# A change to a kernel

A Trainium2 kernel in Tile for eight cores. Each change is traced through the code before it is run; then its result is given, and at the end why.

## The inputs

From the reference program:

~~~python
D_MODEL = 1024
BATCH = 1
SEQ = 1024
DEPTH = 1
SSD_EXPAND = 2
SSD_INNER = SSD_EXPAND * D_MODEL
SSD_HEAD_DIM = 64
SSD_HEADS = SSD_INNER // SSD_HEAD_DIM
SSD_GROUPS = 4
SSD_HEADS_PER_GROUP = SSD_HEADS // SSD_GROUPS
SSD_STATE = 128
SSD_CONV = 4
SSD_CHUNK = 128
SSD_CONV_DIM = SSD_INNER + 2 * SSD_GROUPS * SSD_STATE
POOL_WINDOWS = (2, 4, 8, 16)
POOL_GROUPS = len(POOL_WINDOWS)
POOL_WIDTH = D_MODEL
POOL_GROUP_DIM = POOL_WIDTH // POOL_GROUPS
FFN_HIDDEN = 2816
FFN_CONV = 3
N_BRANCHES = 2
N_MOD = 6
EPS = 1e-6
IN_WIDTH = SSD_INNER + SSD_CONV_DIM + SSD_HEADS + POOL_WIDTH + N_BRANCHES * D_MODEL
kernel_name = "hybrid_ssd_pool_convglu_adaln_block"
_first_inputs = setup_float32
_narrow_inputs = setup_float32
~~~

The reference program's inputs, by name, type and shape, before any split over the cores:

~~~text
x: bfloat16 [1, 1024, 1024]
c: bfloat16 [1, 1024]
w_ada: bfloat16 [1, 1024, 6144]
b_ada: bfloat16 [1, 6144]
g_norm1: bfloat16 [1, 1024]
w_in: bfloat16 [1, 1024, 8224]
ssd_conv_w: bfloat16 [1, 4, 3072]
ssd_conv_b: bfloat16 [1, 3072]
ssd_dt_bias: bfloat16 [1, 32]
ssd_a_log: bfloat16 [1, 32]
ssd_d: bfloat16 [1, 32]
g_ssd_norm: bfloat16 [1, 2048]
w_ssd_out: bfloat16 [1, 2048, 1024]
w_pool_grp: bfloat16 [1, 4, 256, 256]
pool_scale: bfloat16 [1, 1024]
w_pool_out: bfloat16 [1, 1024, 1024]
w_out: bfloat16 [1, 1024, 1024]
g_norm2: bfloat16 [1, 1024]
w_ffn_in: bfloat16 [1, 1024, 5632]
ffn_conv_w: bfloat16 [1, 3, 2816]
ffn_conv_b: bfloat16 [1, 2816]
w_ffn_out: bfloat16 [1, 2816, 1024]
g_final: bfloat16 [1024]
~~~

## The kernel

This version passes the check below. Parts that the changes do not touch are left out, as marked.

~~~python
from contextlib import ExitStack
import numpy as np
import ml_dtypes
import concourse.bass as bass
import concourse.tile as tile
from concourse.libnrt import ArmIdentity, get_dma_mask_from_physical
from concourse import mybir
BF = mybir.dt.bfloat16
F32 = mybir.dt.float32
ALU = mybir.AluOpType
ACTF = mybir.ActivationFunctionType
GROUPS = [list(range(8))]
EPS = 1e-6
NW = 31
def input_shard_spec():
    return {}
def _tables():
    i = np.arange(128)
    ident = np.eye(128, dtype=np.float32)
    tri = (i[:, None] <= i[None, :]).astype(np.float32)
    sel = np.zeros((128, 32), np.float32)
    for s in range(3):
        sel[s * 32 + np.arange(32), np.arange(32)] = 1.0
    consts = np.concatenate([ident, tri, sel], axis=1).astype(ml_dtypes.bfloat16)
    band = np.zeros((8, 128, 3, 128), np.float32)
    for r in range(8):
        w = 2 ** (r // 2 + 1)
        d = i[None, :] - i[:, None]
        inw = ((d >= 0) & (d < w)).astype(np.float32)
        cnt = np.minimum(i + 1, w).astype(np.float32)
        band[r, :, 0] = inw / cnt[None, :] - ident
        band[r, :, 1] = inw / w - ident
        dp = d + 128
        band[r, :, 2] = ((dp >= 0) & (dp < w)).astype(np.float32) / w
    return consts, band.reshape(8 * 128, 384).astype(ml_dtypes.bfloat16)
def kernel(tc: tile.TileContext, ins: dict, outs: list) -> None:
    nc = tc.nc
    V, S, T, G, Q = nc.vector, nc.scalar, nc.tensor, nc.gpsimd, nc.sync
# ... lines 39 to 45 left out
    def xchg(dst, src, pattern, repeat):
        with tc.collective(replica_groups=GROUPS, shared_outs=[dst], sems=1) as cc:
            (rs,) = cc.sems
            kw = {"repeat": pattern} if repeat else {"rearrange": pattern}
            inc = cc.remote_dma_broadcast_einops(dst, src, remote_sem=rs, **kw)
            cc.wait_inc(rs, inc, acquire=[dst])
            return cc.last_trigger
    def after(dma, trig):
        tc.add_manual_dep(
            dma.ins,
            trig.ins.name,
            mybir.DependencyInfo(mybir.DependencyClass.Sync, mybir.DependencyReason.DATA),
            reason="behind the exchange on the DMA engines",
        )
    def arms(engines):
        for arm in tc.SwitchCoreId(engines):
            mates = [ArmIdentity(int(arm) // 8 * 8 + j, n=512) for j in range(8)]
            yield arm, arm.logical % 8, {m.logical % 8: m.pa for m in mates}
    def order(later, first):
        tc.add_manual_dep(
            later.ins,
            first.ins.name,
            mybir.DependencyInfo(mybir.DependencyClass.NoSync, mybir.DependencyReason.DATA),
            reason="queue order",
        )
# ... lines 71 to 77 left out
    ):
        es1 = ExitStack()
        c1 = es1.enter_context(tc.sbuf_pool(name="c1", bufs=1))
        t1 = es1.enter_context(tc.sbuf_pool(name="t1", bufs=2))
        def wtile(shape, name, dt=BF):
            return wt.tile(shape, dt, name=name, tag="w")
        def psA(name="psa"):
            return pA.tile([128, 512], F32, name=name, tag="a")
        rot = [0]
        def psR(name):
            i = rot[0] % 7
            rot[0] += 1
            pool, tag = ((pA, "a"), (pB, "b"), (pA, "a"), (pC, "c"), (pA, "a"), (pB, "b"), (pC, "c"))[i]
            return pool.tile([128, 512], F32, name=name, tag=tag)
        wi = ins["w_in"][0].rearrange("(k p) n -> p k n", p=128)
        wada_v = ins["w_ada"][0].rearrange("(p k) n -> p k n", k=8)
        al32 = cs.tile([128, 32], BF, name="al32")
        S.dma_start(out=al32[:], in_=ins["ssd_a_log"][:, :].partition_broadcast(128))
        c_sb = cs.tile([128, 8], BF, name="c_sb")
        S.dma_start(out=c_sb[:], in_=ins["c"][0].rearrange("(p k) -> p k", k=8))
        xt = [wtile([128, 2, 1024], "xt%d" % q) for q in range(4)]
        def load_x(c):
            return Q.dma_start(out=xt[c // 2][:, c % 2, :], in_=ins["x"][0, 128 * c : 128 * c + 128, :])
# ... lines 101 to 104 left out
        bada0 = cs.tile([1, 256], BF, name="bada0")
# ... lines 106 to 108 left out
        consts = cs.tile([128, 288], BF, name="consts")
        G.dma_start(out=consts[:], in_=consts_d[:, :])
        rows0 = cs.tile([8, 128], BF, name="rows0")
        G.dma_start(out=rows0[:], in_=ins["g_norm1"][0].rearrange("(k c) -> k c", c=128))
        rows1 = cs.tile([32, 128], BF, name="rows1")
# ... lines 114 to 118 left out
            in_=cw[:, 0:2048].rearrange("k (r b c) -> k r b c", r=8, c=128)[:, bass.ds(pid, 1), :, :],
        )
        G.dma_start(
            out=rows1[8:12, :],
            in_=cw[:, 2048:3072].rearrange("k (g c) -> k g c", c=128)[:, bass.ds(par * 4 + grp, 1), :],
        )
        G.dma_start(out=rows1[16:18, :], in_=cb[0:2048].rearrange("(r b c) -> r b c", r=8, c=128)[bass.ds(pid, 1), :, :])
        G.dma_start(
            out=rows1[18:19, :], in_=cb[2048:3072].rearrange("(g c) -> g c", c=128)[bass.ds(par * 4 + grp, 1), :]
        )
        a32 = cs.tile([128, 32], F32, name="a32")
        ia = S.activation(a32[:], al32[:], ACTF.Exp)
        sc = cs.tile([128, 8], BF, name="sc")
        order(S.activation(sc[:], c_sb[:], ACTF.Silu), ia)
        ident = consts[:, 0:128]
        tri = cs.tile([128, 128], F32, name="tri")
        V.tensor_copy(tri[:], consts[:, 128:256])
        sel = consts[0:96, 256:288]
        ones_bf = cs.tile([128, 128], BF, name="ones_bf")
        V.memset(ones_bf[:], 1.0)
        tribig = cs.tile([128, 128], BF, name="tribig")
        V.tensor_scalar(out=tribig[:], in0=tri[:], scalar1=-1.0e30, scalar2=1.0e30, op0=ALU.mult, op1=ALU.add)
        ones_f = cs.tile([128, 128], F32, name="ones_f")
        V.memset(ones_f[:], 1.0)
        mhalf = cs.tile([128, 4], F32, name="mhalf")
        V.memset(mhalf[:], -0.5)
        eps_t = cs.tile([128, 1], F32, name="eps_t")
        V.memset(eps_t[:], EPS)
        i_snd = []
        def mod_part(parts, tag):
            ps = psA("mod")
            for j, (w, col, bt, bc_) in enumerate(parts):
                for k in range(8):
                    T.matmul(ps[:, j : j + 1], w[:, k, col : col + 128], sc[:, k : k + 1], start=(k == 0), stop=False)
                T.matmul(ps[:, j : j + 1], bt[0:1, bc_ : bc_ + 128], ones_bf[0:1, 0:1], start=False, stop=True)
            n = len(parts)
            snd = cs.tile([128, n], F32, name="msnd" + tag)
            i_snd.append(V.tensor_copy(snd[:], ps[:, 0:n]))
            rcv = cs.tile([128, 8, n], F32, name="mrcv" + tag)
            return snd, rcv
        msnd0, mrcv0 = mod_part([(wada0, 128 * j, bada0, 128 * j) for j in range(2)], "0")
        trig0 = xchg(mrcv0[:], msnd0[:], "R p f -> S p R f", True)
        mod0 = mrcv0[:].rearrange("p r f -> p (r f)")
        for c in range(4, 8):
# ... lines 163 to 165 left out
        wdt = c1.tile([128, 8, 4], BF, name="wdt")
# ... lines 167 to 170 left out
        band = c1.tile([128, 3, 128], BF, name="band")
# ... lines 172 to 175 left out
        bada1 = cs.tile([1, 512], BF, name="bada1")
# ... lines 177 to 180 left out
        Q.dma_start(out=wgt[:, :, 128:256], in_=wi[:, :, bass.ds(pid * 128 + 7200, 128)])
        Q.dma_start(out=wgt[:, :, 0:128], in_=wi[:, :, bass.ds(pid * 128 + 6176, 128)])
        uT = [wtile([128, 2, 1024], "uT%d" % q) for q in range(4)]
        x_own = cs.tile([128, 1024], BF, name="x_own")
        Q.dma_start(out=x_own[:], in_=ins["x"][0, bass.ds(pid * 128, 128), :])
        pr = psA("rowsT")
        T.matmul(pr[:, 0:8], rows0[:], consts[0:8, 0:8], start=True, stop=True)
        g1c = cs.tile([128, 8], F32, name="g1c")
        i_g1c = V.tensor_copy(g1c[:], pr[:, 0:8])
        i_msnd0 = i_snd[0]
        a1 = cs.tile([128, 8], F32, name="a1")
        V.scalar_tensor_tensor(out=a1[:], in0=mod0[:, 8:16], scalar=1.0, in1=g1c[:], op0=ALU.add, op1=ALU.mult)
        s1 = mod0[:, 0:8]
        def uT_k(k):
            return uT[k // 2][:, k % 2, :]
        ssq = cs.tile([128, 8], F32, name="ssq")
        rs1 = cs.tile([128, 8], F32, name="rs1")
        diag = c1.tile([128, 8, 128], BF, name="diag", tag="diag")
        snd2 = c1.tile([128, 8, 3, 128], BF, name="snd2")
        junk2 = snd2[:].rearrange("p a b l -> p (a b l)")
        def norm_sq(c, eng):
            src = xt[c // 2][:, c % 2, :]
            if eng == "a":
                return S.activation(junk2[:, 0:1024], src, ACTF.Square, accum_out=ssq[:, c : c + 1])
            return V.scalar_tensor_tensor(
                out=junk2[:, 1024:2048], in0=src, scalar=1.0, in1=src, op0=ALU.mult, op1=ALU.mult,
                accum_out=ssq[:, c : c + 1],
            )
        def norm_rs(c0, c1_):
            hs = slice(c0, c1_)
            ve = t1.tile([128, 4], F32, name="ve")
            n = c1_ - c0
            V.tensor_scalar(out=ve[:, 0:n], in0=ssq[:, hs], scalar1=1.0 / 1024, scalar2=EPS, op0=ALU.mult, op1=ALU.add)
            ip = G.tensor_tensor(out=rs1[:, hs], in0=ve[:, 0:n], in1=mhalf[:, 0:n], op=ALU.pow)
            for c in range(c0, c1_):
                idg = V.tensor_scalar(out=diag[:, c, :], in0=ident, scalar1=rs1[:, c : c + 1], scalar2=None, op0=ALU.mult)
            return ip, idg
        def make_uT(half):
            ev = {}
            for k in range(8):
                ps = psR("xT")
                for i in range(4):
                    c = 4 * half + i
                    T.matmul(
                        ps[:, 128 * i : 128 * i + 128],
                        xt[c // 2][:, c % 2, 128 * k : 128 * k + 128],
                        diag[:, c, :],
                        start=True,
                        stop=True,
                    )
                dst = uT_k(k)[:, 512 * half : 512 * half + 512]
                if k % 2 == 0:
                    ev["a"] = S.activation(dst, ps[:], ACTF.Identity, bias=s1[:, k : k + 1], scale=a1[:, k : k + 1])
                else:
                    ev["v"] = V.tensor_scalar(
                        out=dst, in0=ps[:], scalar1=a1[:, k : k + 1], scalar2=s1[:, k : k + 1], op0=ALU.mult, op1=ALU.add
                    )
            return ev
# ... lines 239 to 250 left out
        sd4 = cs.tile([128, 4], BF, name="sd4")
        lates.append(G.dma_start(out=sd4[:], in_=ins["ssd_d"][:, bass.ds(pid * 4, 4)].partition_broadcast(128)))
        db4 = cs.tile([128, 4], BF, name="db4")
        lates.append(G.dma_start(out=db4[:], in_=ins["ssd_dt_bias"][:, bass.ds(pid * 4, 4)].partition_broadcast(128)))
# ... lines 255 to 259 left out
        norm_rs(4, 8)
        pr1 = psA("rowsT1")
        T.matmul(pr1[:, 0:32], rows1[:], consts[0:32, 0:32], start=True, stop=True)
        colT = cs.tile([128, 32], F32, name="colT")
        V.tensor_copy(colT[:], pr1[:, 0:32])
        gcol = cs.tile([128, 2], BF, name="gcol")
        V.tensor_copy(gcol[:], colT[:, 20:22])
        T_last = [None]
        def proj(ps, w, col, half, k0=0, k1=8):
            first = None
            for k in range(k0, k1):
                i = T.matmul(
                    ps[:],
                    w[:, k, col : col + 128],
                    uT_k(k)[:, 512 * half : 512 * half + 512],
                    start=(k == 0),
                    stop=(k == 7),
                )
                first = first or i
            T_last[0] = i
            return first
        post = [c1.tile([128, 1024], BF, name="post%d" % q) for q in range(2)]
        bcp = c1.tile([128, 2, 1024], BF, name="bcp")
        post += [bcp[:, 0, :], bcp[:, 1, :]]
        def tapcol(blk, k):
            i = k * 2 + blk if blk < 2 else 8 + k
            return colT[:, i : i + 1]
# ... lines 287 to 289 left out
        def conv_pair(blks, half):
            o = 512 * half
            accs, raws = [], []
            for blk in blks:
                ps = psR("proj")
                w, col = ((wxs, 128 * blk) if blk < 2 else (wBC, 128 * (blk - 2)))
                prs.append((proj(ps, w, col, half), T_last[0]))
                rw = raw[blk // 2][:, blk % 2, :]
                S.copy(rw[:, o : 512 + o], ps[:])
                acc = t1.tile([128, 512], F32, name="acc")
                G.tensor_scalar(
                    out=acc[:], in0=rw[:, o : 512 + o], scalar1=tapcol(blk, 3), scalar2=colT[:, 16 + blk : 17 + blk], op0=ALU.mult, op1=ALU.add
                )
                accs.append(acc)
                raws.append(rw)
            for k in (2, 1, 0):
                d = 3 - k
                lo = d if half == 0 else 0
                for blk, rw, acc in zip(blks, raws, accs):
                    V.scalar_tensor_tensor(
                        out=acc[:, lo:512],
                        in0=rw[:, o + lo - d : o + 512 - d],
                        scalar=tapcol(blk, k),
                        in1=acc[:, lo:512],
                        op0=ALU.mult,
                        op1=ALU.add,
                    )
            for blk, acc in zip(blks, accs):
                dst = post[blk][:, o : o + 512] if blk < 2 else bcp[:, bass.ds(par, 1), o : o + 512]
                src = acc[:] if blk < 2 else acc[:].unsqueeze(1)
                silus.append(S.activation(dst, src, ACTF.Silu))
        dx = cs.tile([128, 8, 4], F32, name="dx")
        dt = cs.tile([128, 32], F32, name="dt")
        nda = cs.tile([128, 8, 4], F32, name="nda")
        nac = cs.tile([128, 64], F32, name="nac")
        etot = cs.tile([128, 32], F32, name="etot")
        dif = cs.tile([128, 32], F32, name="dif")
        dte = cs.tile([128, 32], F32, name="dte")
        spl = cs.tile([128, 3, 32], BF, name="spl")
        acT = cs.tile([96, 128], BF, name="acT")
        def dt_proj():
            ps = psA("dtp")
            for c in range(8):
                for k in range(8):
# ... lines 334 to 340 left out
            idx = V.tensor_tensor(
                out=dx[:],
                in0=ps[:, 0:32].rearrange("p (c h) -> p c h", h=4),
                in1=db4[:].unsqueeze(1).to_broadcast([128, 8, 4]),
                op=ALU.add,
            )
            na = cs.tile([128, 8, 4], F32, name="na")
            V.scalar_tensor_tensor(out=na[:], in0=dx[:], scalar=-1.0, in1=dx[:], op0=ALU.mult, op1=ALU.min)
            ex = cs.tile([128, 8, 4], F32, name="ex")
            S.activation(ex[:], na[:], ACTF.Exp)
            ln = cs.tile([128, 8, 4], F32, name="ln")
            i_ln.append(S.activation(ln[:], ex[:], ACTF.Ln, bias=1.0))
            return ln, idx
        def dt_rest(ln):
            V.scalar_tensor_tensor(
                out=dt[:].rearrange("p (c h) -> p c h", h=4), in0=dx[:], scalar=0.0, in1=ln[:], op0=ALU.max, op1=ALU.add
            )
            V.tensor_tensor(
                out=nda[:],
                in0=dt[:].rearrange("p (c h) -> p c h", h=4),
                in1=a32[:, bass.ds(V_pid * 4, 4)].unsqueeze(1).to_broadcast([128, 8, 4]),
                op=ALU.mult,
            )
        def dt_acum():
            nda2 = nda[:].rearrange("p c h -> p (c h)")
            ps2 = psA("acp")
            i_acp = T.matmul(ps2[:, 0:32], tri[:], nda2, start=True, stop=True)
            order(i_acp, i_zp[1])
            T.matmul(ps2[:, 32:64], ones_f[:], nda2, start=True, stop=True)
            V.tensor_copy(nac[:], ps2[:, 0:64])
            V.tensor_tensor(out=dif[:], in0=nac[:, 0:32], in1=nac[:, 32:64], op=ALU.subtract)
            V.tensor_copy(spl[:, 0, :], nac[:, 0:32])
            r1 = cs.tile([128, 32], F32, name="r1")
            V.tensor_tensor(out=r1[:], in0=nac[:, 0:32], in1=spl[:, 0, :], op=ALU.subtract)
            V.tensor_copy(spl[:, 1, :], r1[:])
            r2 = cs.tile([128, 32], F32, name="r2")
            V.tensor_tensor(out=r2[:], in0=r1[:], in1=spl[:, 1, :], op=ALU.subtract)
            V.tensor_copy(spl[:, 2, :], r2[:])
        def dt_split():
            ps3 = psA("act")
            T.matmul(ps3[0:96, 0:128], spl[:].rearrange("p a b -> p (a b)"), ident, start=True, stop=True)
            V.tensor_copy(acT[:], ps3[0:96, 0:128])
        V_pid = pid
# ... lines 384 to 387 left out
        i_bcp = silus[-1]
        with tc.collective(replica_groups=GROUPS, shared_outs=[bcp[:]], sems=1, alternate_barrier_sems=True) as cb2:
            for arm, rank, by_rank in arms([mybir.EngineType.Pool]):
                mask = get_dma_mask_from_physical(by_rank[rank].phys, by_rank[rank ^ 1].phys)
                cb2.remote_dma(
                    bcp[:, rank % 2, :],
                    bcp[:, rank % 2, :],
                    remote_sem=cb2.sems[0],
                    pid=by_rank[rank ^ 1].pnc,
                    routing_id=by_rank[rank ^ 1].rid,
                    dma_engine_mask=mask,
                )
                cb2.wait_inc(cb2.sems[0], mask.bit_count(), acquire=[bcp[:]])
        ln, idx = dt_proj()
        dd = c1.tile([128, 2, 128], BF, name="dd")
        dcol = cs.tile([128, 2], F32, name="dcol")
        for b in range(2):
            for h in range(2):
                i = V.tensor_copy(dcol[64 * h : 64 * h + 64, b : b + 1], sd4[64 * h : 64 * h + 64, 2 * b + h : 2 * b + h + 1])
                order(i, idx)
            V.tensor_scalar(out=dd[:, b, :], in0=ident, scalar1=dcol[:, b : b + 1], scalar2=None, op0=ALU.mult)
        dt_rest(ln)
        conv_pair((0, 1), 1)
        i_zp = []
        sz = c1.tile([128, 2, 1024], BF, name="sz")
        def z_block(b, half):
            ps = psR("proj")
            i = proj(ps, wz, 128 * b, half)
            order(i, prs[-1][1])
            i_zp.append(T_last[0])
            o = 512 * half
            silus.append(S.activation(sz[:, b, o : o + 512], ps[:], ACTF.Silu))
            order(silus[-1], i_ln[0])
        snd1 = c1.tile([128, 8, 2, 128], BF, name="snd1")
        rcv1 = cs.tile([128, 8, 2, 128], BF, name="rcv1")
        rcv2 = cs.tile([128, 8, 3, 128], BF, name="rcv2")
        snd3 = c1.tile([128, 8, 128], BF, name="snd3")
        rcv3 = cs.tile([128, 8, 128], BF, name="rcv3")
        st = cs.tile([128, 4, 64], F32, name="st")
        stb = [cs.tile([128, 4, 64], BF, name="stb%d" % q) for q in range(2)]
        def ssd_pre(half):
            o = 512 * half
            p1b = psA("tpB")[:].bitcast(BF)
            BT = t1.tile([128, 4, 128], BF, name="BT")
            for i in range(4):
                T.transpose(p1b[:, 128 * i : 128 * i + 128], post[2][:, o + 128 * i : o + 128 * i + 128], ident)
            S.copy(BT[:].rearrange("p a b -> p (a b)"), p1b[:, 0:512])
            p3 = psA("cb")
            for i in range(4):
                sl = slice(o + 128 * i, o + 128 * i + 128)
                T.matmul(p3[:, 128 * i : 128 * i + 128], post[2][:, sl], post[3][:, sl], start=True, stop=True)
            cbm = t1.tile([128, 4, 128], BF, name="cbm")
            V.tensor_copy(cbm[:].rearrange("p c l -> p (c l)"), p3[:])
            p2b = psA("tpX")[:].bitcast(BF)
            for i in range(4):
                for b in range(2):
                    T.transpose(
                        p2b[:, 256 * i + 128 * b : 256 * i + 128 * b + 128],
                        post[b][:, o + 128 * i : o + 128 * i + 128],
                        ident,
                    )
            xdt = t1.tile([128, 4, 4, 64], BF, name="xdt")
            V.tensor_tensor(
                out=xdt[:].rearrange("p c h q -> p (c h) q"),
                in0=p2b.rearrange("p (c q) -> p c q", q=64),
                in1=dt[:, 16 * half : 16 * half + 16].unsqueeze(2).to_broadcast([128, 16, 64]),
                op=ALU.mult,
            )
            xde = t1.tile([128, 4, 4, 64], BF, name="xde")
            return BT, xdt, xde, cbm
        def ssd_A(c, pre):
# ... lines 459 to 461 left out
            bc = pB.tile([128, 4, 128], F32, name="bc", tag="b")
            for h in range(4):
                T.matmul(
                    bc[:, h, :],
                    sel[:, 4 * c + h : 4 * c + h + 1].to_broadcast([96, 128]),
                    acT[:],
                    start=(h == 0),
                    stop=False,
                    skip_group_check=True,
                )
            Cp = None
            if c > 0:
                E = t1.tile([128, 4, 128], BF, name="E")
                S.activation(E[:], bc[:], ACTF.Exp, scale=-1.0)
                Cp = t1.tile([128, 4, 128], BF, name="Cp")
                G.tensor_tensor(
                    out=Cp[:], in0=E[:], in1=post[3][:, tok].unsqueeze(1).to_broadcast([128, 4, 128]), op=ALU.mult
                )
            i_mask = T.matmul(
                bc[:].rearrange("p h l -> p (h l)"),
                ident,
                tribig[:].unsqueeze(1).to_broadcast([128, 4, 128]),
                start=False,
                stop=True,
                skip_group_check=True,
            )
            dec = t1.tile([128, 4, 128], BF, name="dec")
            for h in range(4):
                i_dec = S.activation(
                    dec[:, h, :], bc[:, h, :], ACTF.Exp, bias=nac[:, 4 * c + h : 4 * c + h + 1], scale=-1.0
                )
                order(i_dec, exps[1])
            G.tensor_tensor(
                out=xde[:, i, :, :],
                in0=xdt[:, i, :, :],
                in1=dte[:, 4 * c : 4 * c + 4].unsqueeze(2).to_broadcast([128, 4, 64]),
                op=ALU.mult,
            )
            return dec, Cp, i_mask
        def ssd_M(c, pre, dec):
            M = t1.tile([128, 4, 128], BF, name="M")
            V.tensor_tensor(
                out=M[:], in0=dec[:], in1=pre[3][:, c % 4, :].unsqueeze(1).to_broadcast([128, 4, 128]), op=ALU.mult
            )
            return M
        def ssd_B(c, pre, M, Cp):
            BT, xdt, xde, cbm = pre
            i = c % 4
            tok = slice(128 * c, 128 * c + 128)
            yb = pC.tile([128, 512], F32, name="yb", tag="c")
            for b in range(2):
                T.matmul(
                    yb[:, 128 * b : 128 * b + 128], dd[:, b, :], post[b][:, tok], start=True, stop=False,
                    skip_group_check=True,
                )
                for hh in range(2):
                    h = 2 * b + hh
                    T.matmul(
                        yb[64 * hh : 64 * hh + 64, 128 * b : 128 * b + 128],
                        xdt[:, i, h, :],
                        M[:, h, :],
                        start=False,
                        stop=(c == 0),
                        skip_group_check=True,
                    )
                    if c > 0:
                        last = T.matmul(
                            yb[64 * hh : 64 * hh + 64, 128 * b : 128 * b + 128],
                            stb[(c - 1) % 2][:, h, :],
                            Cp[:, h, :],
                            start=False,
                            stop=True,
                            skip_group_check=True,
                        )
            if c < 7:
                sp = pD.tile([128, 512], F32, name="sp", tag="d")
                T.matmul(
                    sp[:, 0:256], BT[:, i, :], xde[:, i, :, :].rearrange("p h q -> p (h q)"), start=True, stop=True
                )
                spv = sp[:, 0:256].rearrange("p (h q) -> p h q", q=64)
                if c == 0:
                    V.tensor_copy(st[:], spv)
                else:
                    for h in range(4):
                        V.scalar_tensor_tensor(
                            out=st[:, h, :],
                            in0=st[:, h, :],
                            scalar=etot[:, 4 * c + h : 4 * c + h + 1],
                            in1=spv[:, h, :],
                            op0=ALU.mult,
                            op1=ALU.add,
                        )
                G.tensor_copy(stb[c % 2][:], st[:])
            yz = t1.tile([128, 2, 128], BF, name="yz")
            V.tensor_tensor(
                out=yz[:], in0=yb[:, 0:256].rearrange("p (b l) -> p b l", l=128), in1=sz[:, :, tok], op=ALU.mult
            )
            sq = t1.tile([128, 2, 128], BF, name="sq")
            V.tensor_tensor(out=sq[:], in0=yz[:], in1=yz[:], op=ALU.mult)
            i_s2 = V.tensor_tensor(
                out=snd2[:, c, 0:2, :], in0=yz[:], in1=gcol[:].unsqueeze(2).to_broadcast([128, 2, 128]), op=ALU.mult
            )
            return yb, sq, i_s2
        def ssd_C(c, yb, sq, _):
            for b in range(2):
                last = T.matmul(yb[:, 256:384], ones_bf[:], sq[:, b, :], start=(b == 0), stop=(b == 1))
            S.copy(snd2[:, c, 2, :], yb[:, 256:384])
            return last
        ptok = c1.tile([128, 8, 128], BF, name="ptok", tag="diag")
        def gate_units(q, half, dst, behind=None):
            hold = {}
            def first():
                hold["ps"] = psA("gate")
                i0 = proj(hold["ps"], wgt, 128 * q, half, 0, 4)
                if behind is not None:
                    order(i0, behind)
            def second():
                proj(hold["ps"], wgt, 128 * q, half, 4, 8)
                S.activation(
                    dst[:, 4 * half : 4 * half + 4], hold["ps"][:].rearrange("p (c l) -> p c l", l=128), ACTF.Tanh, scale=0.5
                )
            return [first, second]
        def ptok_units(half):
            hold = {}
            def part(i0):
                if i0 == 0:
                    hold["ps"] = psA("ptok")
                ps = hold["ps"]
                for i in range(i0, i0 + 2):
# ... lines 591 to 599 left out
                if i0 == 2:
                    S.copy(ptok[:, 4 * half : 4 * half + 4, :], ps[:].rearrange("p (c l) -> p c l", l=128))
            return [lambda: part(0), lambda: part(2)]
        def band_unit(half):
            ps = psA("pool")
            for i in range(4):
                c = 4 * half + i
                T.matmul(
                    ps[:, 128 * i : 128 * i + 128], ptok[:, c, :], band[:, 0 if c == 0 else 1, :], start=True, stop=(c == 0)
                )
                if c > 0:
                    T.matmul(ps[:, 128 * i : 128 * i + 128], ptok[:, c - 1, :], band[:, 2, :], start=False, stop=True)
            V.tensor_copy(snd1[:, 4 * half : 4 * half + 4, 1, :], ps[:].rearrange("p (c l) -> p c l", l=128))
        units = ptok_units(0) + ptok_units(1)
# ... lines 614 to 616 left out
        def fill(n):
            for _ in range(n):
                if units:
                    units.pop(0)()
# ... lines 621 to 627 left out
        exps = [
            S.activation(etot[:], nac[:, 32:64], ACTF.Exp, scale=-1.0),
            S.activation(dte[:], dif[:], ACTF.Exp),
        ]
        for e in exps:
            for i in silus:
                order(e, i)
        msnd1, mrcv1 = mod_part([(wada1[j // 2], 128 * (j % 2), bada1, 128 * j) for j in range(4)], "1")
        trig1 = xchg(mrcv1[:], msnd1[:], "R p f -> S p R f", True)
        mod1 = mrcv1[:].rearrange("p r f -> p (r f)")
        esx = ExitStack()
        cx = esx.enter_context(tc.collective(replica_groups=GROUPS, shared_outs=[rcv1[:], rcv2[:], rcv3[:]], sems=3))
        st_A, st_B, i_bc = {}, {}, {}
        for c in range(8):
            dec, Cp, i_bc[c] = ssd_A(c, pre[c // 4])
            if c == 6:
                m16 = cs.tile([128, 32], BF, name="m16")
                i_m16 = V.tensor_copy(m16[:], mod1)
                prm = psA("modT")
                i_mt = T.matmul(prm[0:32, 0:128], m16[:], ident, start=True, stop=True)
                mrow = cs.tile([32, 128], BF, name="mrow")
                V.tensor_scalar(out=mrow[:], in0=prm[0:32, 0:128], scalar1=0.5, scalar2=None, op0=ALU.mult)
                order(i_mt, i_bc[5])
                order(i_m16, st_B[4][2])
            if c == 6:
                units += gate_units(0, 0, snd3, i_bc[6])
            fill(1)
            if c > 0:
                st_B[c - 1] = ssd_B(c - 1, pre[(c - 1) // 4], *st_A[c - 1])
            if c == 1:
                pre.append(ssd_pre(1))
            elif c != 3:
                fill(1)
            M = ssd_M(c, pre[c // 4], dec)
            st_A[c] = (M, Cp)
            if c > 1:
                ssd_C(c - 2, *st_B[c - 2])
        fill(99)
        inc1 = cx.remote_dma_broadcast_einops(rcv1[:], snd1[:], remote_sem=cx.sems[0], rearrange="R p S b l -> S p R b l")
        st_B[7] = ssd_B(7, pre[1], *st_A[7])
        ssd_C(6, *st_B[6])
        last7 = ssd_C(7, *st_B[7])
        inc2 = cx.remote_dma_broadcast_einops(rcv2[:], snd2[:], remote_sem=cx.sems[1], rearrange="R p S b l -> S p R b l")
        gates_d = nc.dram_tensor("gate_rows", [32, 128], BF)
        i_gd = Q.dma_start(out=gates_d[:, :], in_=mrow[:])
        after(i_gd, cx.last_trigger)
        gate1b = cs.tile([128, 1024], BF, name="gate1b")
        gate2b = cs.tile([128, 1024], BF, name="gate2b")
        for t, r in ((gate1b, 0), (gate2b, 24)):
            after(
                Q.dma_start(
                    out=t[:], in_=gates_d[r : r + 8, :].rearrange("(o r) c -> o (r c)", o=1).partition_broadcast(128)
                ),
                i_gd,
            )
        for u in gate_units(0, 1, snd3, last7):
            u()
        inc3 = cx.remote_dma_broadcast_einops(rcv3[:], snd3[:], remote_sem=cx.sems[2], rearrange="R p S l -> S p R l")
        trig3 = cx.last_trigger
        cx.wait_inc(cx.sems[0], inc1, acquire=[rcv1[:]])
        cx.wait_inc(cx.sems[1], inc2, acquire=[rcv2[:]])
        cx.wait_inc(cx.sems[2], inc3, acquire=[rcv3[:]])
        esx.close()
        wpg = wtile([128, 4, 2, 256], "wpg")
        after(Q.dma_start(out=wpg[:], in_=ins["w_pool_grp"][0].rearrange("g (i p) n -> p g i n", p=128)), i_bcp)
# ... lines 693 to 707 left out
        rows2 = cs.tile([128, 128], BF, name="rows2")
        rows3 = cs.tile([128, 128], BF, name="rows3")
# ... lines 710 to 713 left out
        after(Q.dma_start(out=rows2[66:88, :], in_=ins["ffn_conv_b"][0].rearrange("(i c) -> i c", c=128)), trig1)
        after(Q.dma_start(out=rows3[0:8, :], in_=ins["g_norm2"][0].rearrange("(k c) -> k c", c=128)), trig1)
        after(Q.dma_start(out=rows3[8:16, :], in_=ins["pool_scale"][0].rearrange("(k c) -> k c", c=128)), trig1)
# ... lines 717 to 725 left out
        es2 = ExitStack()
        c2 = es2.enter_context(tc.sbuf_pool(name="c2", bufs=1, reuse_waits="tile"))
        t2 = es2.enter_context(tc.sbuf_pool(name="t2", bufs=2, reuse_waits="tile"))
        gfin = c2.tile([128, 1024], BF, name="gfin")
        after(Q.dma_start(out=gfin[:], in_=ins["g_final"].rearrange("(o d) -> o d", o=1).partition_broadcast(128)), trig3)
        pr2 = psA("rowsT")
        T.matmul(pr2[:, 0:128], rows2[:], ident, start=True, stop=True)
        T.matmul(pr2[:, 128:256], rows3[:], ident, start=True, stop=True)
        fcol = cs.tile([128, 88], F32, name="fcol")
        V.tensor_copy(fcol[:], pr2[:, 0:88])
        g2col = cs.tile([128, 16], F32, name="g2col")
        V.tensor_copy(g2col[:], pr2[:, 128:144])
        psc = g2col[:, 8:16]
        a2 = cs.tile([128, 8], F32, name="a2")
        V.scalar_tensor_tensor(out=a2[:], in0=mod1[:, 16:24], scalar=1.0, in1=g2col[:, 0:8], op0=ALU.add, op1=ALU.mult)
        s2 = mod1[:, 8:16]
        pb = c2.tile([128, 8, 128], BF, name="pb")
        for half in range(2):
            ps = psA("pg")
            for jj in range(4):
                j = 4 * half + jj
# ... lines 747 to 755 left out
            V.tensor_tensor(
                out=pb[:, 4 * half : 4 * half + 4, :],
                in0=ps[:].rearrange("p (c l) -> p c l", l=128),
                in1=psc[:, 4 * half : 4 * half + 4].unsqueeze(2).to_broadcast([128, 4, 128]),
                op=ALU.mult,
            )
        mb_ = c2.tile([128, 22 * 128], BF, name="mb", tag="sA")
        mb = mb_[:, 0:2048].bitcast(F32).rearrange("p (a b) -> p a b", b=128)
        for half in range(2):
            ps = psA("yb2")
            for jj in range(4):
                j = 4 * half + jj
                for k in range(8):
                    T.matmul(
                        ps[:, 128 * jj : 128 * jj + 128],
                        wpo[k // 2][:, k % 2, 128 * j : 128 * j + 128],
                        pb[:, k, :],
                        start=(k == 0),
                        stop=(k == 7),
                    )
            V.scalar_tensor_tensor(
                out=mb[:, 4 * half : 4 * half + 4, :],
                in0=rcv1[:, 4 * half : 4 * half + 4, 0, :],
                scalar=1.0,
                in1=ps[:].rearrange("p (c l) -> p c l", l=128),
                op0=ALU.add,
                op1=ALU.mult,
            )
        vl = c2.tile([128, 8, 128], F32, name="vl", tag="sC")
        vs = vl[:, 0:4, :]
        rv = rcv2[:].rearrange("p (g t) b l -> p g t b l", t=2)
        V.tensor_tensor(out=vs, in0=rv[:, :, 0, 2, :], in1=rv[:, :, 1, 2, :], op=ALU.add)
        lnv = vl[:, 4:8, :]
        S.activation(lnv, vs, ACTF.Ln, bias=eps_t[:], scale=1.0 / 512)
        rsg = c2.tile([128, 4, 128], BF, name="rsg")
        S.activation(rsg[:], lnv, ACTF.Exp, scale=-0.5)
        yn_ = c2.tile([128, 22 * 128], BF, name="yn", tag="sB")
        yn = yn_[:, 0:2048].rearrange("p (a b) -> p a b", b=128)
        for g in range(4):
            i_yn = V.tensor_tensor(
                out=yn[:, 4 * g : 4 * g + 4, :].rearrange("p (r b) l -> p r b l", b=2),
                in0=rcv2[:, 2 * g : 2 * g + 2, 0:2, :],
                in1=rsg[:, g, :].unsqueeze(1).unsqueeze(1).to_broadcast([128, 2, 2, 128]),
                op=ALU.mult,
            )
        for q in range(4):
            i = V.tensor_tensor(
                out=wou[q][:], in0=wou[q][:], in1=gate1b[:].unsqueeze(1).to_broadcast([128, 2, 1024]), op=ALU.mult
            )
            order(i, i_yn)
        mT = c2.tile([128, 8, 128], BF, name="mT")
        for half in range(2):
            ps = psA("ya")
            for jj in range(4):
                j = 4 * half + jj
                for k in range(16):
                    T.matmul(
                        ps[:, 128 * jj : 128 * jj + 128],
                        wso[k // 2][:, k % 2, 128 * j : 128 * j + 128],
                        yn[:, k, :],
# ... lines 816 to 818 left out
            ga = t2.tile([128, 4, 128], F32, name="ga")
            V.scalar_tensor_tensor(
# ... lines 821 to 823 left out
                in1=ps[:].rearrange("p (c l) -> p c l", l=128),
                op0=ALU.add,
                op1=ALU.mult,
            )
            V.tensor_tensor(
                out=mT[:, 4 * half : 4 * half + 4, :], in0=ga[:], in1=mb[:, 4 * half : 4 * half + 4, :], op=ALU.add
            )
        h1b = c2.tile([128, 1024], BF, name="h1b")
        h1 = c2.tile([128, 1024], F32, name="h1")
        ssh = cs.tile([128, 3], F32, name="ssh")
        h1src = []
        pieces = ((0, 512), (512, 768), (768, 1024))
        for hh, (n0, n1) in enumerate(pieces):
            ps = psA("mix")
            sl = slice(n0, n1)
            po = ps[:, 0 : n1 - n0]
            T.matmul(po, ident, x_own[:, sl], start=True, stop=False)
            for k in range(8):
                T.matmul(po, mT[:, k, :], wou[k // 2][:, k % 2, sl], start=False, stop=(k == 7))
            junk = t2.tile([128, 512], BF, name="junkA")
            S.activation(junk[:, 0 : n1 - n0], po, ACTF.Square, accum_out=ssh[:, hh : hh + 1])
            V.tensor_copy(h1b[:, sl], po)
            h1src.append((sl, po))
# ... lines 847 to 865 left out
        def rs_of(ss, name):
            v1 = cs.tile([128, 1], F32, name=name + "v")
            V.tensor_tensor(out=v1[:], in0=ss[:, 0:1], in1=ss[:, 1:2], op=ALU.add)
            v2 = cs.tile([128, 1], F32, name=name + "w")
            V.tensor_scalar(out=v2[:], in0=v1[:], scalar1=1.0 / 1024, scalar2=EPS, op0=ALU.mult, op1=ALU.add)
            v3 = cs.tile([128, 1], F32, name=name + "u")
            V.tensor_scalar(out=v3[:], in0=ss[:, 2:3], scalar1=1.0 / 1024, scalar2=v2[:], op0=ALU.mult, op1=ALU.add)
            r = cs.tile([128, 1], F32, name=name + "r")
            G.tensor_tensor(out=r[:], in0=v3[:], in1=mhalf[:, 0:1], op=ALU.pow)
            return r
        rs2 = rs_of(ssh, "rs2")
        dg2 = cs.tile([128, 128], BF, name="dg2")
        V.tensor_scalar(out=dg2[:], in0=ident, scalar1=rs2[:], scalar2=None, op0=ALU.mult)
        vT = c2.tile([128, 8, 128], BF, name="vT")
        for half in range(2):
            ps = psA("vT")
            for i in range(4):
                k = 4 * half + i
                T.matmul(ps[:, 128 * i : 128 * i + 128], h1b[:, 128 * k : 128 * k + 128], dg2[:], start=True, stop=True)
            for i in range(4):
                k = 4 * half + i
                if half == 0:
                    S.activation(
                        vT[:, k, :], ps[:, 128 * i : 128 * i + 128], ACTF.Identity, bias=s2[:, k : k + 1], scale=a2[:, k : k + 1]
                    )
                else:
                    V.tensor_scalar(
# ... lines 893 to 896 left out
                        op0=ALU.mult,
                        op1=ALU.add,
                    )
        for sl, po in h1src:
            S.copy(h1[:, sl], po)
        NB = 22
        gbuf = c2.tile([128, NB, 130], BF, name="gbuf")
        act = c2.tile([128, 22 * 128], BF, name="act", tag="sA")[:].rearrange("p (a b) -> p a b", b=128)
        sil = c2.tile([128, 22 * 128], BF, name="sil", tag="sB")[:].rearrange("p (a b) -> p a b", b=128)
        hrcv = c2.tile([128, 9, 2 * NB], BF, name="hrcv")
        V.memset(hrcv[:, 0, :], 0.0)
        for i0 in range(0, NB, 4):
            n = min(4, NB - i0)
            ps = psR("fg")
            for i in range(n):
                for k in range(8):
# ... lines 913 to 919 left out
                    )
            S.copy(gbuf[:, i0 : i0 + n, 2:130], ps[:, 0 : 128 * n].rearrange("p (c l) -> p c l", l=128))
            fa = t2.tile([128, 4, 128], F32, name="fa")
            for i in range(n):
                ii = i0 + i
                G.tensor_scalar(
# ... lines 926 to 929 left out
                    op0=ALU.mult,
                    op1=ALU.add,
                )
                for k in (1, 0):
                    V.scalar_tensor_tensor(
# ... lines 935 to 938 left out
                        op0=ALU.mult,
                        op1=ALU.add,
                    )
            S.activation(sil[:, i0 : i0 + n, 2:128], fa[:, 0:n, 2:128], ACTF.Silu)
        hsnd = cs.tile([128, NB, 2], BF, name="hsnd")
        V.tensor_copy(hsnd[:], gbuf[:, :, 128:130])
        trigh = xchg(hrcv[:, 1:9, :], hsnd[:].rearrange("p i t -> p (i t)"), "R p f -> S p R f", True)
        V.tensor_copy(gbuf[:, :, 0:2], hrcv[:, bass.ds(pid, 1), :].rearrange("p o (i t) -> p (o i) t", t=2))
        fe = cs.tile([128, NB, 2], F32, name="fe")
        ft = cs.tile([128, NB, 2], F32, name="ft")
        def bc2(k):
            return fcol[:, 22 * k : 22 * k + 22].unsqueeze(2).to_broadcast([128, NB, 2])
        V.tensor_tensor(out=fe[:], in0=gbuf[:, :, 2:4], in1=bc2(2), op=ALU.mult)
        V.tensor_tensor(out=fe[:], in0=fe[:], in1=bc2(3), op=ALU.add)
# ... lines 953 to 976 left out
        h2 = c2.tile([128, 1024], F32, name="h2", tag="sC")
        ssf = cs.tile([128, 3], F32, name="ssf")
        fin = c2.tile([128, 1024], BF, name="fin")
        orc = [wtile([128, 2, 1024], "orc%d" % q) for q in range(4)]
        own = out[0].rearrange("(r p) d -> p r d", p=128)
        with tc.collective(replica_groups=GROUPS, shared_outs=[t[:] for t in orc], sems=7) as cc:
            for hh, (n0, n1) in enumerate(pieces):
# ... lines 984 to 993 left out
                junk = t2.tile([128, 512], BF, name="junkA")
# ... lines 995 to 1002 left out
            for arm, rank, by_rank in arms([mybir.EngineType.Pool, mybir.EngineType.SP, mybir.EngineType.Activation]):
                masks = {r: get_dma_mask_from_physical(by_rank[r].phys, by_rank[0].phys) for r in range(1, 8)}
                if rank == 0:
                    cc.wait_entry_barrier(synchronizes=[])
                    Q.dma_start(out=own[:, 0, :], in_=fin[:])
                    for r in (1, 4, 2, 5, 3, 6, 7):
                        land = orc[r // 2][:, r % 2, :]
                        cc.wait_inc(cc.sems[r - 1], masks[r].bit_count(), acquire=[land])
                        (Q if r < 4 else S).dma_start(out=own[:, r, :], in_=land)
                else:
# ... lines 1013 to 1022 left out
~~~

## The check

Each version is built for the chip and then run in the instruction-level simulator with its race detector on. The run must end, and the outputs must be finite and agree with the reference within bounds. A version can fail by a data race, a semaphore race, a deadlock, NaN or inf, wrong values, a read of memory that it has not written, or a refusal by the build. The simulator fills memory that was never written with NaN and refuses most reads of bytes that still belong to an earlier tile. Tile gives a tile its slot at its first write; tiles of one tag take their slots in the order in which the code first writes them, while other ready work may be reordered; a deadlock over slots is found when the kernel is built. The race detector takes semaphore waits and drains, with what follows from them, as order. Queue order serves between TensorE's matmuls and transposes, except in the row-tile case below; on another engine it does not order a compute instruction's write after an earlier compute instruction's read, whatever the distance. It also counts as data races, when nothing orders them, two engines on one PSUM bank and 32-partition quadrant, reads included; two matmuls from different row tiles of one tiling mode into one bank and quadrant; and two Pool instructions in which different Q7 cores both read or both write the same 16 partitions, the cores being counted from each operand's start partition. A wait on an engine's compute instruction covers its earlier compute instructions. Most reads of SBUF or PSUM bytes last written under another tensor's name are refused, padding included.

## Change 1, to the kernel above

~~~diff
--- before.py
+++ after.py
@@ -134,6 +134,8 @@
         tri = cs.tile([128, 128], F32, name="tri")
         V.tensor_copy(tri[:], consts[:, 128:256])
         sel = consts[0:96, 256:288]
+        c512 = cs.tile([128, 1], BF, name="c512")
+        V.memset(c512[:], 1.0 / 512)
         ones_bf = cs.tile([128, 128], BF, name="ones_bf")
         V.memset(ones_bf[:], 1.0)
         tribig = cs.tile([128, 128], BF, name="tribig")
@@ -196,8 +198,8 @@
         ssq = cs.tile([128, 8], F32, name="ssq")
         rs1 = cs.tile([128, 8], F32, name="rs1")
         diag = c1.tile([128, 8, 128], BF, name="diag", tag="diag")
-        snd2 = c1.tile([128, 8, 3, 128], BF, name="snd2")
-        junk2 = snd2[:].rearrange("p a b l -> p (a b l)")
+        sz = c1.tile([128, 2, 1024], BF, name="sz")
+        junk2 = sz[:].rearrange("p b l -> p (b l)")
         def norm_sq(c, eng):
             src = xt[c // 2][:, c % 2, :]
             if eng == "a":
@@ -409,7 +411,6 @@
         dt_rest(ln)
         conv_pair((0, 1), 1)
         i_zp = []
-        sz = c1.tile([128, 2, 1024], BF, name="sz")
         def z_block(b, half):
             ps = psR("proj")
             i = proj(ps, wz, 128 * b, half)
@@ -420,7 +421,8 @@
             order(silus[-1], i_ln[0])
         snd1 = c1.tile([128, 8, 2, 128], BF, name="snd1")
         rcv1 = cs.tile([128, 8, 2, 128], BF, name="rcv1")
-        rcv2 = cs.tile([128, 8, 3, 128], BF, name="rcv2")
+        rcv2 = cs.tile([128, 8, 129], F32, name="rcv2")
+        snd2 = c1.tile([128, 8, 129], F32, name="snd2")
         snd3 = c1.tile([128, 8, 128], BF, name="snd3")
         rcv3 = cs.tile([128, 8, 128], BF, name="rcv3")
         st = cs.tile([128, 4, 64], F32, name="st")
@@ -559,13 +561,13 @@
             sq = t1.tile([128, 2, 128], BF, name="sq")
             V.tensor_tensor(out=sq[:], in0=yz[:], in1=yz[:], op=ALU.mult)
             i_s2 = V.tensor_tensor(
-                out=snd2[:, c, 0:2, :], in0=yz[:], in1=gcol[:].unsqueeze(2).to_broadcast([128, 2, 128]), op=ALU.mult
+                out=snd2[:].bitcast(BF)[:, c, 0:256].rearrange("p (b l) -> p b l", b=2), in0=yz[:], in1=gcol[:].unsqueeze(2).to_broadcast([128, 2, 128]), op=ALU.mult
             )
             return yb, sq, i_s2
         def ssd_C(c, yb, sq, _):
             for b in range(2):
-                last = T.matmul(yb[:, 256:384], ones_bf[:], sq[:, b, :], start=(b == 0), stop=(b == 1))
-            S.copy(snd2[:, c, 2, :], yb[:, 256:384])
+                last = T.matmul(yb[:, 256:257], sq[:, b, :], c512[:], start=(b == 0), stop=(b == 1))
+            S.copy(snd2[:, c, 128:129], yb[:, 256:257])
             return last
         ptok = c1.tile([128, 8, 128], BF, name="ptok", tag="diag")
         def gate_units(q, half, dst, behind=None):
@@ -667,7 +669,7 @@
         st_B[7] = ssd_B(7, pre[1], *st_A[7])
         ssd_C(6, *st_B[6])
         last7 = ssd_C(7, *st_B[7])
-        inc2 = cx.remote_dma_broadcast_einops(rcv2[:], snd2[:], remote_sem=cx.sems[1], rearrange="R p S b l -> S p R b l")
+        inc2 = cx.remote_dma_broadcast_einops(rcv2[:], snd2[:], remote_sem=cx.sems[1], rearrange="R p S f -> S p R f")
         gates_d = nc.dram_tensor("gate_rows", [32, 128], BF)
         i_gd = Q.dma_start(out=gates_d[:, :], in_=mrow[:])
         after(i_gd, cx.last_trigger)
@@ -781,20 +783,29 @@
                 op0=ALU.add,
                 op1=ALU.mult,
             )
-        vl = c2.tile([128, 8, 128], F32, name="vl", tag="sC")
-        vs = vl[:, 0:4, :]
-        rv = rcv2[:].rearrange("p (g t) b l -> p g t b l", t=2)
-        V.tensor_tensor(out=vs, in0=rv[:, :, 0, 2, :], in1=rv[:, :, 1, 2, :], op=ALU.add)
-        lnv = vl[:, 4:8, :]
-        S.activation(lnv, vs, ACTF.Ln, bias=eps_t[:], scale=1.0 / 512)
+        rv = rcv2[:].rearrange("p (g t) f -> p g t f", t=2)
+        vs = cs.tile([128, 4, 1], F32, name="vs")
+        i_vs = V.scalar_tensor_tensor(
+            out=vs[:], in0=rv[:, :, 0, 128:129], scalar=EPS, in1=rv[:, :, 1, 128:129], op0=ALU.add, op1=ALU.add
+        )
+        rsg4 = cs.tile([128, 4], F32, name="rsg4")
+        G.tensor_tensor(out=rsg4[:], in0=vs[:].rearrange("p g o -> p (g o)"), in1=mhalf[:], op=ALU.pow)
+        dg4 = c2.tile([128, 4, 128], BF, name="dg4")
         rsg = c2.tile([128, 4, 128], BF, name="rsg")
-        S.activation(rsg[:], lnv, ACTF.Exp, scale=-0.5)
+        psg = psA("rsg")
+        for g in range(4):
+            V.tensor_scalar(out=dg4[:, g, :], in0=ident, scalar1=rsg4[:, g : g + 1], scalar2=None, op0=ALU.mult)
+            T.matmul(psg[:, 128 * g : 128 * g + 128], ones_bf[:], dg4[:, g, :], start=True, stop=True)
+            if g % 2:
+                S.copy(
+                    rsg[:, g - 1 : g + 1, :].rearrange("p g l -> p (g l)"), psg[:, 128 * g - 128 : 128 * g + 128]
+                )
         yn_ = c2.tile([128, 22 * 128], BF, name="yn", tag="sB")
         yn = yn_[:, 0:2048].rearrange("p (a b) -> p a b", b=128)
         for g in range(4):
             i_yn = V.tensor_tensor(
                 out=yn[:, 4 * g : 4 * g + 4, :].rearrange("p (r b) l -> p r b l", b=2),
-                in0=rcv2[:, 2 * g : 2 * g + 2, 0:2, :],
+                in0=rcv2[:].bitcast(BF)[:, 2 * g : 2 * g + 2, 0:256].rearrange("p r (b l) -> p r b l", b=2),
                 in1=rsg[:, g, :].unsqueeze(1).unsqueeze(1).to_broadcast([128, 2, 2, 128]),
                 op=ALU.mult,
             )
~~~

### Trace

1. Hunks in order.
 - Hunk 1 adds `c512`, BF [128,1], in `cs`, set by a VectorE memset to 1/512.
 - Hunk 2 moves `sz` (BF [128,2,1024], pool `c1`) up, and `junk2` becomes a flat view of it.
 - Hunk 3 removes the later `sz` allocation.
 - Hunk 4 makes `rcv2` (`cs`) and `snd2` (`c1`) F32 [128,8,129].
 - Hunk 5 writes the gated y through `snd2[:].bitcast(BF)[:, c, 0:256]`. `ssd_C` now swaps the matmul operands, writes one column `yb[:, 256:257]`, and copies it to `snd2[:, c, 128:129]`.
 - Hunk 6 changes the exchange pattern to "R p S f -> S p R f".
 - Hunk 7 drops `vl` (tag sC) and the Ln/Exp pair. It adds `vs`, `rsg4`, `dg4` and a bank `psg` (tag "a"), and `yn` reads a bitcast of `rcv2`.

2. Scratch on `sz`. `junk2` has 2*1024 = 2048 BF elements. `norm_sq` writes 0:1024 from ScalarE and 1024:2048 from VectorE, so both fit. Does anything read the scratch as data? `ssd_B` reads `sz[:, :, tok]`, and `z_block` writes `sz[:, b, o : o + 512]` for b and half in 0..1. The calls are in left-out lines, but the removed version had the same four writes as the only source of those reads. The scratch and the real data carry the same tensor name, so the name rule is met. The b=1 half was last written by VectorE and is then written by ScalarE. Tile tracks write-after-write across engines and emits the semaphore, and `norm_sq` feeds `rs1`, `diag` and `uT`, which `proj` needs before any z value exists. That chain closes it.

3. Is `snd2` now wholly written before the send, having lost its scratch writes? For each c, VectorE writes BF 0:256, which is F32 words 0:128 (512 bytes). `ssd_C` writes word 128. The stride per c is 516 bytes, so chunk 0 covers 0:516, chunk 3 covers 1548:2064 and chunk 7 covers 3612:4128. `ssd_C` runs for c-2 = 0..5 in the loop (c=2..7), then for 6 and 7 by the explicit calls. `ssd_B` runs for 0..6 in the loop and for 7 after it. All 4128 bytes are written before `inc2`, so there is no hole. Starts at multiples of 516 are 4-byte aligned, legal for both dtypes.

4. The new matmul in `ssd_C`: stationary `sq[:, b, :]` is [128 channels, 128 tokens] and moving `c512` is [128,1]. The result at partition l is the sum over channels of sq[ch, l]/512, with shape [128,1], matching `yb[:, 256:257]`. Both operands are BF, and 1/512 is exact in BF. The memset of `c512` stands far ahead in the code and Tile makes the matmul wait for it. The token index has moved to partitions, which the receiver must respect.

5. Can the start flag on b=0 harm columns 0:256 of `yb`? The Trainium skill's PSUM page says `first_mm` clears bits over the bank and quadrants, not data. The accumulations in 0:256 are complete, because `sq` comes from `yz`, which reads `yb[:, 0:256]` after them. The second matmul, b=1, finds column 256's bit set and adds. ScalarE reads exactly that written column. VectorE's read of the bank precedes the matmul through `sq`, and the copy waits on the matmul, so the bank has one engine at a time.

6. `sq` slots: `t1` has bufs=2. At c=4, `ssd_B(3)` writes sq of chunk 3, then `ssd_C(2)` reads chunk 2. Two are live. The slot for chunk 3 was chunk 1's, read by `ssd_C(1)` at c=3. There is no cycle.

7. Exchange shapes: source [128,8,129] reads as p S f and destination [128,8,129] as p R f. The pattern has the same rank as `snd3`'s "R p S l". `inc2` is returned by the call and passed to `cx.wait_inc(cx.sems[1], inc2, acquire=[rcv2[:]])`, so a changed engine count would travel with it. `shared_outs` still names `rcv2[:]`, and each sender's 129 words land at its own R, so 8*129 words are filled.

8. Receiver: `rv` is [128,4,2,129], and its slices at 128:129 are [128,4,1], equal to `vs`. The result is (a + EPS) + b, the mean over two ranks' 256 channels each, plus EPS. The former value was Ln(sum/512 + EPS) followed by Exp(-0.5), the same quantity. `rsg4` uses GpSimd pow on SBUF with `mhalf` [128,4] filled with -0.5; the shapes are [128,4] on all three operands. The base is a mean of squares plus 1e-6, thus positive, so no NaN arises. There is no PSUM operand on GpSimd.

9. Broadcast: `dg4[:, g, :]` is ident scaled per partition, so row l carries rsg4[l,g] at column l. `ones_bf` transposed times it gives every partition m the value rsg4[l,g] at column l, the layout `yn` wants. Slices by hand: at g=1 the copy takes `psg[:, 0:256]` into `rsg[:, 0:2, :]`; at g=3 it takes `psg[:, 256:512]` into `rsg[:, 2:4, :]`. All 512 columns are covered. The extra rounding of `dg4` to BF is the rounding `rsg` already had; the product with one is exact.

10. Does TensorE at g=2 collide with ScalarE reading columns 0:256 of the same bank? The two instructions lie in one PSUM tile on two engines, and Tile orders same-bank pairs of two engines within a tensor. Its start flag clears bits only, leaving columns 0:256 intact. Closed.

11. Slot of `psg`: it is first written after both "yb2" tiles and before "ya". Its readers are two ScalarE copies that need only `psg`, whose inputs come from `rcv2`. `yb2` is freed by `mb`, which needs `rcv1`. None waits on "ya", so the added tile makes no cycle whatever the buffer count of `pA`.

12. The `yn` input: the bitcast gives [128,8,258], the slice [128,2,256], and the rearrangement [128,2,2,128], matching the output and the broadcast of `rsg`. Its bf16 bytes are those that VectorE packed on the sender. `order(i, i_yn)` still has its name.

13. Space and the removed `vl`: `rcv2` falls from 6144 to 4128 bytes, 2016 less in `cs`. `dg4` adds 1024 in `c2`, and `c512`, `vs` and `rsg4` add little. `c1` also loses 2016. Tag sC is still used by `h2`, now its first tile, so one wait on an earlier tile vanishes with that tile. The Ln/Exp removal leaves no reader of `lnv` in the printed lines.

14. Forecast: no fault has been found. The riskiest new access is the TensorE write of `psg` at g=2 beside ScalarE's read of the same bank, closed by both being accesses to the single tile `psg = psA("rsg")`, which Tile serializes. The mixed-dtype `snd2` comes next, closed by the full coverage in step 3. The version is expected to pass.

Verdict before the run: it passes the check (chance of passing: 86 in 100).

### Result

The version passed the check.

## Why change 1 passed

A near version produced NaN or inf:

~~~text
concourse.bass_interp.WorkerFailure: Worker process crashed during simulation: 1 (exit code 1), 2 (exit code 1), 4 (exit code 1), 5 (exit code 1), 6 (exit code 1), 7 (exit code 1), 8 (exit code 1)
Worker 1 raised bass_rust.NonfiniteError: snd2_1593 has 1 nan elements, 0.0030281007751937986%
(The other workers' errors are in this exception's `raised`, and on stderr.)
~~~

From that version to this one:

~~~diff
--- before.py
+++ after.py
@@ -422,6 +422,6 @@
         snd1 = c1.tile([128, 8, 2, 128], BF, name="snd1")
         rcv1 = cs.tile([128, 8, 2, 128], BF, name="rcv1")
-        rcv2 = cs.tile([128, 8, 258], BF, name="rcv2")
-        snd2 = c1.tile([128, 8, 258], BF, name="snd2")
+        rcv2 = cs.tile([128, 8, 129], F32, name="rcv2")
+        snd2 = c1.tile([128, 8, 129], F32, name="snd2")
         snd3 = c1.tile([128, 8, 128], BF, name="snd3")
         rcv3 = cs.tile([128, 8, 128], BF, name="rcv3")
@@ -562,5 +562,5 @@
             V.tensor_tensor(out=sq[:], in0=yz[:], in1=yz[:], op=ALU.mult)
             i_s2 = V.tensor_tensor(
-                out=snd2[:, c, 0:256].rearrange("p (b l) -> p b l", b=2), in0=yz[:], in1=gcol[:].unsqueeze(2).to_broadcast([128, 2, 128]), op=ALU.mult
+                out=snd2[:].bitcast(BF)[:, c, 0:256].rearrange("p (b l) -> p b l", b=2), in0=yz[:], in1=gcol[:].unsqueeze(2).to_broadcast([128, 2, 128]), op=ALU.mult
             )
             return yb, sq, i_s2
@@ -568,5 +568,5 @@
             for b in range(2):
                 last = T.matmul(yb[:, 256:257], sq[:, b, :], c512[:], start=(b == 0), stop=(b == 1))
-            S.copy(snd2[:].bitcast(F32)[:, c, 128:129], yb[:, 256:257])
+            S.copy(snd2[:, c, 128:129], yb[:, 256:257])
             return last
         ptok = c1.tile([128, 8, 128], BF, name="ptok", tag="diag")
@@ -784,5 +784,5 @@
                 op1=ALU.mult,
             )
-        rv = rcv2[:].bitcast(F32).rearrange("p (g t) f -> p g t f", t=2)
+        rv = rcv2[:].rearrange("p (g t) f -> p g t f", t=2)
         vs = cs.tile([128, 4, 1], F32, name="vs")
         i_vs = V.scalar_tensor_tensor(
@@ -806,5 +806,5 @@
             i_yn = V.tensor_tensor(
                 out=yn[:, 4 * g : 4 * g + 4, :].rearrange("p (r b) l -> p r b l", b=2),
-                in0=rcv2[:, 2 * g : 2 * g + 2, 0:256].rearrange("p r (b l) -> p r b l", b=2),
+                in0=rcv2[:].bitcast(BF)[:, 2 * g : 2 * g + 2, 0:256].rearrange("p r (b l) -> p r b l", b=2),
                 in1=rsg[:, g, :].unsqueeze(1).unsqueeze(1).to_broadcast([128, 2, 2, 128]),
                 op=ALU.mult,
~~~

The risk lies in `snd2`, one buffer holding two formats: packed bf16 pairs from `ssd_B` and one F32 mean per chunk from `ssd_C`. The line that keeps it right is `snd2 = c1.tile([128, 8, 129], F32, name="snd2")`, with the bf16 part reached through `snd2[:].bitcast(BF)`.

The near version declared the same bytes as `[128, 8, 258], BF` and wrote the mean through `snd2[:].bitcast(F32)[:, c, 128:129]`. Its message gives 1 NaN in 0.0030281%, which is 1/33024, and 128 × 258 = 33024. The whole tensor has eight times as many elements, so the simulator counted one of its eight slices, in the declared type, BF. The low 16 bits of an F32 are arbitrary mantissa bits, and read as a bf16 they can have an all-ones exponent, hence a NaN. The message names no instruction, but its count fits the send of `snd2[:]`, which moves one such [128, 258] slice to each receiver; the `S.copy` writes only 128 F32 words.

Declared F32, each word of a packed pair takes its sign and exponent from the upper bf16. If that bf16 is finite, so is the word, and the mean is an ordinary F32. The rule comes from the message and the two formats. The bytes sent are the same in both versions.

On a chip. No chip run of this version is shown, and a pass in the simulator leaves that open.

The trace in hindsight. The forecast was right, but no step asked how the finiteness check reads a tensor of mixed formats, so the main risk was left open. Step 3 and step 12 decided coverage and layout, and both recount: 516 bytes per chunk, 4128 in all, 258 bf16 per row.

Step 14 is false where it says "closed by the full coverage in step 3": the near version covered the same 8 × 516 bytes and still failed with 1 NaN in 33024 elements. What closes it is the F32 declaration.

Step 2 rested partly on left-out calls of `z_block` and `norm_sq`. The pass settles, for the simulator, the doubts over the scratch in `sz`, the single-column matmul and the bank shared by `psg`.

To carry over. When a change packs bf16 and F32 into one buffer through bitcasts, check under which dtype the buffer is read or sent (here the declared one, since the send takes `snd2[:]`): finite bf16 pairs read as F32 stay finite, while the low half of an F32 read as bf16 can be NaN to the simulator.
